# A change to a kernel

A Trainium2 kernel in Tile. Each change is traced through the code before it is run; then its result is given, and at the end why.

## The inputs

From the reference program:

~~~python
D_MODEL = 1024
BATCH = 1
SEQ = 1024
DEPTH = 2
N_A = DEPTH // 2
N_B = DEPTH - N_A
CHUNK = 128
D_GATE = D_MODEL
N_GROUPS = 8
GROUP_DIM = D_GATE // N_GROUPS
N_HEADS = 8
HEAD_DIM = 64
V_DIM = 2 * HEAD_DIM
QK_WIDTH = N_HEADS * 2 * HEAD_DIM
V_WIDTH = N_HEADS * V_DIM
Q_BLOCK = 128
D_FF = int(math.ceil(8 * D_MODEL / 3 / 256) * 256)
EPS = 1e-6
kernel_name = "yoco_gmlp_diffattn_alibi_swiglu"
_drawn_inputs = setup_inputs
def setup_inputs(seed: int = 0) -> dict:
    key = jax.random.key(seed)
    ks = jax.random.split(key, 20)
    f32 = jnp.float32
    def w(k, shape, fan_in):
        return jax.random.normal(k, shape, f32) * (fan_in ** -0.5)
    def gain(k, shape):
        return 1.0 + 0.05 * jax.random.normal(k, shape, f32)
    return {
        "x": jax.random.normal(ks[0], (BATCH, SEQ, D_MODEL), f32),
        "a_norm": gain(ks[1], (N_A, D_MODEL)),
        "a_w_in": w(ks[2], (N_A, D_MODEL, 2 * D_GATE), D_MODEL),
        "a_v_norm": gain(ks[3], (N_A, D_GATE)),
        "a_w_sp": w(ks[4], (N_A, N_GROUPS, CHUNK, CHUNK), CHUNK),
        "a_b_sp": 1.0 + 0.1 * jax.random.normal(ks[5], (N_A, N_GROUPS, CHUNK), f32),
        "a_w_out": w(ks[6], (N_A, D_GATE, D_MODEL), D_GATE),
        "ffn_norm": gain(ks[7], (DEPTH, D_MODEL)),
        "ffn_w_gu": w(ks[8], (DEPTH, D_MODEL, 2 * D_FF), D_MODEL),
        "ffn_w_down": w(ks[9], (DEPTH, D_FF, D_MODEL), D_FF),
        "kv_norm": gain(ks[10], (D_MODEL,)),
        "kv_w": w(ks[11], (D_MODEL, QK_WIDTH + V_WIDTH), D_MODEL),
        "b_norm": gain(ks[12], (N_B, D_MODEL)),
        "b_w_q": w(ks[13], (N_B, D_MODEL, QK_WIDTH), D_MODEL),
        "b_lambda": 0.1 * jax.random.normal(ks[14], (N_B, 4, HEAD_DIM), f32),
        "b_subln": gain(ks[15], (N_B, V_DIM)),
        "b_w_o": w(ks[16], (N_B, V_WIDTH, D_MODEL), V_WIDTH),
        "final_norm": gain(ks[17], (D_MODEL,)),
    }
def setup_inputs(seed=0):
    import zlib
    import numpy as np
    out = dict(_drawn_inputs(seed))
    spreads = {}
    factors = {'b_norm': 2.912}
    for name, (base, spread) in spreads.items():
        noise = np.random.default_rng([zlib.crc32(name.encode()), seed]).standard_normal(out[name].shape)
        drawn = base * np.exp(spread * noise) if base else spread * noise
        out[name] = __import__('jax').numpy.asarray(drawn.astype(out[name].dtype))
    for name, factor in factors.items():
        out[name] = (out[name] * factor).astype(out[name].dtype)
    return out
~~~

## The kernel

This version passes the check below. Parts that the changes do not touch are left out, as marked.

~~~python
import math
from contextlib import ExitStack, contextmanager
import concourse.bass as bass
import concourse.tile as tile
from concourse import mybir
from concourse.masks import make_identity
from concourse._compat import with_exitstack
F32 = mybir.dt.float32
F32R = mybir.dt.float32r
BF16 = mybir.dt.bfloat16
AF = mybir.ActivationFunctionType
ALU = mybir.AluOpType
PSUM = bass.MemoryType.PSUM
P = 128
D = 1024
S = 1024
KD = D // P
NT = S // P
# ... lines 19 to 26 left out
class Tensor:
# ... lines 28 to 33 left out
    def _keep(self, i):
        if self.kept is not None:
            self.kept.append(i.ins)
        return i
    @staticmethod
    def note(store, name, i):
        store.setdefault(name, []).append(i.ins)
    @contextmanager
    def keep(self, store, name):
        before = self.kept
# ... lines 44 to 47 left out
    def order(self, store, names):
        line = [i for n in names for i in store[n]]
        info = mybir.DependencyInfo(mybir.DependencyClass.NoSync, mybir.DependencyReason.DATA)
        for a, b in zip(line, line[1:]):
            self.tc.add_manual_dep(b, a.name, info, reason="order of issue")
@with_exitstack
def trunk(ctx, tc, out, x, a_norm, w_z, w_u, gv, w_spT, b_sp, w_out, ffn_norm, w_gu, w_down,
          kv_norm, w_k, w_v, b_norm, w_q, b_lambda, b_subln, w_o, final_norm):
    nc = tc.nc
    V, A, G = nc.vector, nc.scalar, nc.gpsimd
    T = Tensor(tc, nc.tensor)
    def pool(stack, name, bufs=1, **kw):
        return stack.enter_context(tc.tile_pool(name=name, bufs=bufs, reuse_waits="tile", **kw))
    def right(stack, name, bufs=1):
        return pool(stack, name, bufs, side="right")
    const = ctx.enter_context(tc.tile_pool(name="const", bufs=1))
# ... lines 64 to 70 left out
    mhalf = const.tile([P, 1], F32, name="mhalf")
    V.memset(mhalf, -0.5)
# ... lines 73 to 75 left out
    A.activation(junk[:, :1], mhalf, AF.Gelu_apprx_tanh)
# ... lines 77 to 91 left out
    def rstd_of(ss, scale, name):
# ... lines 93 to 95 left out
        G.tensor_tensor(r, m, mhalf, op=ALU.pow)
        return r
    HALF = (slice(0, 512), slice(512, 1024))
    marks = {}
    class Norm:
        def __init__(self, c, acc, sq):
            self.c, self.n, self.acc, self.sq, self.parts = c, c.stop - c.start, acc, sq, []
        def add(self, x, last=False):
            part = self.acc if not self.parts else self.sq()
            A.activation(part, x[:, self.c], AF.Square)
            if not self.parts or last == "part":
                self.parts.append(part)
            else:
                return (V if last else G).tensor_tensor(self.acc, self.acc, part, op=ALU.add)
        def finish(self, col, row, name=None):
            nt = self.n // P
            with T.keep(line, name and name + ("col",)):
                for j in range(nt):
                    for i, p in enumerate(self.parts):
                        T.matmul(col[:, j:j + 1], p[:, j * P:j * P + P], mean, start=i == 0, stop=i == len(self.parts) - 1)
            m = sm.tile([P, 4], F32, name="nm4")
            i = V.tensor_scalar(m[:, :nt], col[:, :nt], EPS, None, ALU.add)
# ... lines 118 to 124 stand in the diff
            return r
    def scale(x, c, row, gain=None):
        n = c.stop - c.start
        if gain is None:
            return V.tensor_tensor(x[:, c], x[:, c], row[:, :n], op=ALU.mult)
        return V.scalar_tensor_tensor(x[:, c], x[:, c], gain, row[:, :n], ALU.mult, ALU.mult)
    def split(hi, lo, src):
        A.copy(hi, src)
        return V.tensor_tensor(lo, src, hi.bitcast(F32), op=ALU.subtract)
    def new_hT(*pools):
        hi, lo = [], []
        for h in range(2):
            hp = pools[h % len(pools)]
            hi.append(hp.tile([P, KD, 512], F32R, name="hT_hi", tag="hT"))
            lo.append(hp.tile([P, KD, 512], F32R, name="hT_lo", tag="hT"))
        return hi, lo
    class Pieces:
        def __init__(self, raw_pool, raw_tag, w_pools, pattern):
            self.raw, self.raw_tag, self.w, self.pattern, self.n = raw_pool, raw_tag, w_pools, pattern, 0
        def __call__(self, ap, gain=None, raw=None, parts=1):
# ... lines 145 to 151 left out
            lo = p.tile([P, 1024], F32R, name="w_lo")
            if gain is None:
                for i in range(parts):
                    c = slice(i * 1024 // parts, (i + 1) * 1024 // parts)
                    split(hi[:, c], lo[:, c], raw[:, c])
            elif gain.shape[1] == 2:
                for k in range(2):
                    c = slice(k * 512, k * 512 + 512)
                    A.activation(hi[:, c], raw[:, c], AF.Copy, scale=gain[:, k:k + 1])
                    i = V.scalar_tensor_tensor(lo[:, c], raw[:, c], gain[:, k:k + 1], hi[:, c].bitcast(F32), ALU.mult, ALU.subtract)
                    T.note(line, ("vlo", self.n), i)
            else:
                v = raw.rearrange("p (k c) -> p k c", c=P)
                G.tensor_tensor(v, v, gain.unsqueeze(2).broadcast_to([P, KD, P]), op=ALU.mult)
                for i in range(parts):
                    c = slice(i * 1024 // parts, (i + 1) * 1024 // parts)
                    split(hi[:, c], lo[:, c], raw[:, c])
            return hi, lo
    def mm3(ps, terms, name=None):
# ... lines 171 to 176 left out
    line = {}
    def proj_rows(mmp, hT, get_piece, ncb, post, name, skip=0):
        hi, lo = hT
        for cb in range(ncb):
            ws = [get_piece(cb, kp) for kp in range(4)]
            for t in range(0 if cb else skip, NT):
# ... lines 183 to 185 left out
                for k in range(KD):
                    wh, wl = ws[k // 2]
                    cs = slice((k % 2) * 512, (k % 2) * 512 + 512)
                    terms.append(((hi[h][:, k, c], lo[h][:, k, c]), (wh[:, cs], wl[:, cs])))
                mm3(ps, terms, (name, cb, t))
                post(cb, t, ps)
    x_v = x.rearrange("(k p) s -> k p s", p=P)
    out_v = out.rearrange("(k p) s -> k p s", p=P)
    fgains = []
    xscr = [tc.dram_tile([NT, P, D], F32, name=f"xscr{i}") for i in range(4)]
    ascr = [tc.dram_tile([7, NF // 2, P, 512], F32, name=f"ascr{i}") for i in range(2)]
    vscr = tc.dram_tile([H, P, NT, 2 * P], F32R, name="vscr")
    oscr = tc.dram_tile([2, P, H, S], F32R, name="oscr")
# ... lines 199 to 207 stand in the diff
            hi, lo = {}, {}
            early_at = "T3" if layer else "T4"
            for n in ("B11", "B21", "T1", "T2", "B22", "T3", "T4"):
# ... lines 211 to 217 stand in the diff
                    A.copy(near, src)
                A.copy(hi[n][:, k], src)
                src = src if near is None else near
                T.note(line, ("lo", layer, n, k), V.tensor_tensor(lo[n][:, k], src, hi[n][:, k].bitcast(F32), op=ALU.subtract))
            h0, h1 = HALF
            def difference(name, to, a, b):
                T.note(line, ("d", layer) + name, (V if name == ("T2", 3) else G).tensor_tensor(to, a, b, op=ALU.subtract))
                return to
            sources = {
                "B11": lambda k: entry.scale(k, 0), "B21": lambda k: entry.scale(k + 4, 0), "B22": lambda k: entry.scale(k + 4, 1),
                "T1": lambda k: difference(("T1", k), xt[k][:, h0], entry.scale(k, 1), xt[k][:, h0]),
                "T2": lambda k: difference(("T2", k), xt[k][:, h0], xt[k + 4][:, h1], xt[k][:, h0]),
                "T3": lambda k: difference(("T3", k), xt[k][:, h1], xt[k + 4][:, h1], xt[k][:, h1]),
                "T4": lambda k: difference(("T4", k), xt[k][:, h0], xt[k + 4][:, h0], xt[k][:, h0])}
# ... lines 232 to 236 left out
            with tc.high_priority(offset=AHEAD):
                for n in ("B11", "B21", "B22", "T1", "T2"):
                    for k in range(4):
                        put(n, k, sources[n](k), stage() if n[0] == "T" else None)
            if layer:
                names = [("scale", 1, 0, k) for k in range(KD)] + [("lo", 1, n, k) for n in ("B11", "B21") for k in range(4)]
                for i, m in zip((3, 7, 11, 14, 17), range(3, KD)):
                    names.insert(i, ("sum", 1, 1, m))
                T.order(line, names)
            else:
                T.order(line, [("outlo", 2, 0), ("sum", 0, 0, 0), ("sum", 0, 0, 1), ("outlo", 2, 1), ("sum", 0, 0, 2), ("sum", 0, 0, 3), ("outlo", 2, 2)])
                wl = lambda i: ("outlo", 6, i)
                sc = lambda k: ("scale", 0, 0, k)
# ... lines 250 to 257 stand in the diff
                    T.note(line, name, split(w[:, 0], w[:, 1], src))
                    return w
                near = stage().rearrange("p (k c) -> p k c", c=P)[:, :src.shape[1]]
                A.copy(near, src)
                A.copy(w[:, 0], src)
                T.note(line, name, V.tensor_tensor(w[:, 1], near, w[:, 0].bitcast(F32), op=ALU.subtract))
                return w
            def multiply(ps, w, b, start, name):
                for k in range(4):
                    with T.keep(line, name + (k,)):
                        T.matmul(ps, w[:, 0, k], hi[b][:, k], start=start and k == 0, stop=False, skip_group_check=not start)
                        T.matmul(ps, w[:, 0, k], lo[b][:, k], start=False, stop=False, skip_group_check=not start)
                        T.matmul(ps, w[:, 1, k], hi[b][:, k], start=False, stop=k == 3, skip_group_check=not start)
# ... lines 271 to 274 left out
            def sums(j, gu):
                raw = (raw1 if n_raw[0] % 2 else raw0).tile([P, 2, 2, 4, P], F32, name="graw")
                n_raw[0] += 1
                nc.sync.dma_start(out=raw.rearrange("p a b k c -> p (a b k c)"), in_=w_gu[layer, j, gu])
                a11, a12, a21, a22 = raw[:, 0, 0], raw[:, 0, 1], raw[:, 1, 0], raw[:, 1, 1]
                s4, s3, s2, s1 = (sp.tile([P, 4, P], F32, name=n) if j or not gu else early[:, i]
                                  for i, n in enumerate(("S4", "S3", "S2", "S1")))
                T.note(line, ("S1", layer, j, gu), G.tensor_tensor(s1, a21, a22, op=ALU.add))
                T.note(line, ("S2", layer, j, gu), G.tensor_tensor(s2, s1, a11, op=ALU.subtract))
                T.note(line, ("S3", layer, j, gu), G.tensor_tensor(s3, a11, a21, op=ALU.subtract))
                return a11, a12, a22, s1, s2, s3, s4
            def sum4(j, gu, a12, s2, s4):
                T.note(line, ("S4", layer, j, gu), G.tensor_tensor(s4, a12, s2, op=ALU.subtract))
            def store(j, g, u, place=None):
                (G if j else V).tensor_tensor(g, g, u, op=ALU.mult)
                if place is not None:
                    nc.sync.dma_start(out=ascr[place, j], in_=g)
            def store_sums(j, a11, a12, a21, a22, room):
                s1, s2, s3, s4 = room
                for to, x, y, op_, place in ((s1, a12, a22, ALU.add, 1), (s2, s1, a11, ALU.subtract, 2), (s3, a11, a12, ALU.subtract, 4),
                                             (s4, a21, s2, ALU.subtract, 3)):
                    G.tensor_tensor(to, x, y, op=op_)
                    nc.sync.dma_start(out=ascr[place, j], in_=to)
            def unit(gu, res):
                def product(ps, src, b, start):
                    multiply(ps, weight(src, ("w", layer, 0, gu, b)), b, start, (layer, 0, gu, b))
                a11, a12, a22, s1, s2, s3, s4 = sums(0, gu)
                sum4(0, gu, a12, s2, s4)
                SRC[gu] = {"T3": s3, "T4": a22}
                Z, Y, X = (p.tile([P, 512], F32, name="mm") for p in mmp)
                product(X, a11, "B11", True)
                c11 = snap(f"c11{gu}", X, 2 - gu)
                yield
                product(Y, a12, "B21", True)
                T.note(line, ("c11", layer, 0, gu), V.tensor_tensor(c11, c11, Y, op=ALU.add))
                yield
                product(Y, s4, "B22", True)
                c12 = snap(f"c12{gu}", Y)
                yield
                product(Z, s1, "T1", True)
                c22 = snap(f"c22{gu}", Z)
# ... lines 316 to 324 stand in the diff
            SUMS, SRC = {}, {}
            def finer(n):
                src = [xt[k + (4 if n == "B21" else 0)][:, h0] for k in range(4)]
                halves = lambda t: t.rearrange("p (k c) -> p k c", k=2)
                names = iter(("c211", "c121", "c210", "c211"))
                f, o = {}, {}
                def room(i):
                    f[i] = halves(xt[i][:, h1] if n == "B21" else op.tile([P, 512], F32, name=next(names)))
                def total(i, x, y):
                    for k in range(2):
# ... lines 335 to 341 stand in the diff
                    room(i)
                total(0, lambda k: src[k][:, q1], lambda k: src[k][:, q0])
                total(2, lambda k: src[k + 2][:, q1], lambda k: src[k][:, q1])
                total(1, lambda k: src[k + 2][:, q1], lambda k: f[0][:, k])
                if n == "T4":
                    parts(0)
                room(3)
                total(3, lambda k: src[k + 2][:, q0], lambda k: f[1][:, k])
                for i in range(n == "T4", 4):
                    parts(i)
                q = lambda k, c: (hi[n][:, k, c], lo[n][:, k, c])
                SUMS[n] = {1: q(slice(0, 2), q0), 2: q(slice(2, 4), q0), 3: q(slice(2, 4), q1), 5: o[0], 6: o[1], 7: o[2], 4: o[3]}
            class Finer:
                def __init__(self, j, n, ag, au, ends):
# ... lines 356 to 359 left out
                    self.s1 = ps["s1"].tile([P, 2, P], F32, name="s1")
                    G.tensor_tensor(self.s1, a21, a22, op=ALU.add)
                    w = weight(ag, ("w", layer, j, n, 1))
                    self.w = {1: w[:, :, 0:2], 2: w[:, :, 2:4]}
                    G.tensor_tensor(a21, a11, a21, op=ALU.subtract)
                    G.tensor_tensor(a11, self.s1, a11, op=ALU.subtract)
                    G.tensor_tensor(a12, a12, a11, op=ALU.subtract)
                def weights(self, i):
                    if i == 5:
                        self.w[5] = weight(self.s1, ("w", layer, self.j, self.n, 5))
# ... lines 370 to 372 left out
                def mul(self, i):
                    ps, start = self.ps[i], i == 1 or i == 2 and self.n == "B21"
# ... lines 375 to 381 left out
            def pair(j):
                c0, c1 = slice(0, 256), slice(256, 512)
                A_ = [sums(j, gu) for gu in range(2)]
                Z, X = ([mmp[i].tile([P, 512], F32, name="mm") for _ in range(n)] for i, n in ((0, 1), (2, 2)))
                W = mmp[0].tile([P, 2, 256], F32, name="mm")
                Z.append(mmp[0].tile([P, 512], F32, name="mm"))
                def product(ps, src, b, gu, start):
                    multiply(ps, weight(src, ("w", layer, j, gu, b)), b, start, (layer, j, gu, b))
                def add(c, ps):
                    V.tensor_tensor(c, c, ps, op=ALU.add)
                (a11g, a12g, a22g, s1g, s2g, s3g, s4g), (a11u, a12u, a22u, s1u, s2u, s3u, s4u) = A_
                product(X[0], a11g, "B11", 0, True)
                c11g = snap("c110", X[0], 2)
                product(Z[0], s1g, "T1", 0, True)
                c22g = snap("c220", Z[0])
                sum4(j, 0, a12g, s2g, s4g)
                product(X[0], s2g, "T2", 0, False)
                c12g = snap("c120", X[0])
                product(X[1], a11u, "B11", 1, True)
                c11u = snap("c111", X[1])
                product(X[0], s3g, "T3", 0, False)
                add(c22g, X[0])
                product(Z[0], s4g, "B22", 0, False)
                add(c12g, Z[0])
                product(Z[1], s1u, "T1", 1, True)
                c22u = snap("c221", Z[1])
                sum4(j, 1, a12u, s2u, s4u)
# ... lines 409 to 414 stand in the diff
                fb = Finer(j, "T4", a22g, a22u, (X[0][:, c0], X[1][:, c0]))
                x = fb.mul(1)
                fb.mul(2)
                c21g = snap("c210", X[0])
                add(c21g[:, c0], x)
                product(X[1], s2u, "T2", 1, False)
                c12u = snap("c121", X[1])
                c21u = op.tile([P, 512], F32, name="c211")
                if j == 1:
                    names = [("d", layer, "T4", 3), ("f", layer, "B21")] + [(s, layer, 1, 0) for s in ("S1", "S2", "S3")]
                    T.order(line, names + [("S1", layer, 1, 1), ("S4", layer, 1, 0), ("f", layer, "T4")])
                for f, cg, cu in ((fa, c11g, c11u), (fb, c21g, c21u)):
# ... lines 427 to 438 left out
                product(X[1], s3u, "T3", 1, False)
                add(c22u, X[1])
                for f, cg, cu in ((fa, c11g, c11u), (fb, c21g, c21u)):
                    f.weights(7)
                    x = f.mul(7)
                    if f is fa:
                        both = cu.rearrange("p (i c) -> p i c", i=2)
                        V.tensor_tensor(both, both, x.unsqueeze(1).broadcast_to([P, 2, 256]), op=ALU.add)
# ... lines 447 to 456 left out
                product(Z[1], s4u, "B22", 1, False)
# ... lines 458 to 463 left out
            for b in ("B11", "B21", "B22", "T1", "T2"):
                for gu in range(2):
                    with tc.high_priority(offset=2 * AHEAD):
                        next(first[gu])
                    names += [(layer, 0, gu, b, k) for k in range(4)]
            for n, at in zip(("col", "row"), ((1, "B11", 0), (1, "B11", 2)) if layer else ((1, "B11", 1), (1, "B11", 3))):
                names.insert(names.index((layer, 0, *at)) + 1, (f"x{layer}", 1, n))
            T.order(line, names)
            for n in ("T3", "T4"):
                ws = [weight(SRC[gu][n], ("w", layer, 0, gu, n)) for gu in range(2)]
                if n == early_at:
                    hi[n] = ps[n].tile([P, 4, 512], F32R, name=n + "h", tag="early")
                for k in range(4):
                    put(n, k, sources[n](k), stage())
                for gu in range(2):
# ... lines 479 to 496 stand in the diff
            c21 = op.tile([P, 512], F32, name="c210")
            A.activation(c21, X, AF.Silu)
            store(0, c11, d11, 0)
            store(0, c22, d22, 6)
            store(0, c12, d12)
            store(0, c21, X1, 5)
            d21 = op.tile([P, 512], F32, name="c211")
            store_sums(0, c11, c12, c21, c22, (d22, d12, d11, d21))
            for j in range(1, NF // 2):
                pair(j)
    class Steps:
        def __init__(self, half, *parts):
# ... lines 509 to 524 left out
    def ffn_down(layer, ascr, xscr, ending):
        half = NF // 2
        with ExitStack() as st:
# ... lines 528 to 532 left out
            if layer:
# ... lines 534 to 536 left out
                w2_p, a0_p = home(pool, "w2"), home(pool, "a0")
# ... lines 538 to 540 left out
            else:
                w2_p, a0_p, w2b_p, a0b_p = (home(pool, n) for n in ("w2", "a0", "w2b", "a0b"))
# ... lines 543 to 548 left out
            W2 = Steps(half, (w2_p, "w2", 5), (w2b_p, "w2b", 6))
# ... lines 550 to 558 left out
            def split(p, src, name, o=None):
                o = p.tile([P, 2, 512], F32R, name="cut") if o is None else o
                A.copy(o[:, 0], src)
                T.note(line, name + ("lo",), V.tensor_tensor(o[:, 1], src, o[:, 0].bitcast(F32), op=ALU.subtract))
                return o
            def operands(acts, ws, name, keep=()):
                return [(split(ca_p, acts[i], name, *keep[2 * i:2 * i + 1]), split(cw_p, ws[i], name, *keep[2 * i + 1:2 * i + 2]))
                        for i in range(half)]
            def multiply(ps, ops, start, c=slice(0, 512), whole=None, name=None):
                n = len(ops)
                whole = n if whole is None else whole
                order = [(i, m) for i in range(whole) for m in range(4)] + [(i, m) for m in range(4) for i in range(whole, n)]
                for at, (i, m) in enumerate(order):
# ... lines 572 to 577 left out
            def product(ps, acts, ws, start, name, then=None, whole=None):
                name = ("product", layer, name)
                ops = operands(acts, ws, name)
                if then is not None:
                    to, x, y = then
                    for i in range(half):
                        s = V.tensor_tensor(to[i], x[i], y[i], op=ALU.subtract)
                        T.order({0: [line[name + ("lo",)][2 * i + 1], s.ins]}, [0])
                multiply(ps, ops, start, whole=whole, name=name)
            def add(ps, half, cb, c=slice(0, 512), after=None, name=None):
                for m in range(4):
                    d = xt[cb * 4 + m][:, half * 512 + c.start:half * 512 + c.stop]
                    i = V.tensor_tensor(d, d, ps[m][:, c], op=ALU.add)
                    if name:
                        T.note(line, ("add", layer, name, m), i)
                    if after:
                        after(cb * 4 + m)
# ... lines 595 to 602 left out
            with tc.issue_after(load(A0, act(2)).ins):
                xt = new_x(xscr)
            add(X, 0, 0)
            Z = four(psp[1])
# ... lines 607 to 616 left out
            note = lambda half, q=None: lambda k: end.add(half, k, q)
            add(Z, 0, 1, after=note(0), name=3)
            Y = four(psp[1])
            product(Y, A0, W4, True, 4, (W4, W4, W2))
            T.order({0: line["add", layer, 3, 0] + line["product", layer, 4, "lo"][2:3]}, [0])
            add(Y, 0, 0, after=note(0))
# ... lines 623 to 625 left out
            add(X, 1, 1, after=note(1), name=5)
            keep = []
            if layer:
                for p, name, n in ((w2_p, "w2", 2), (w2b_p, "w2b", 3), (a0_p, "a0", 2), (a0b_p, "a0b", 3), (w3_p, "w3", 5), (more_p, "more", 1)):
# ... lines 630 to 632 left out
            T.order({0: line["add", layer, 5, 0] + line["operands", layer, "lo"][2 + 2 * layer:3 + 2 * layer]}, [0])
# ... lines 634 to 638 left out
            for q, c in enumerate(end.cols):
                multiply(X, ops, False, c, 0 if q else half - 3, ("down", layer, q))
                add(X, 1, 0, c, note(1, q), ("last", q))
# ... lines 642 to 645 left out
            if layer:
                def adds(q):
                    x, a = ([(n, m) for m in range(4)] for n in (("add", 1, ("last", q)), ("acc", 1, q)))
# ... lines 649 to 651 left out
                for k in range(5, NT):
                    at = names.index(("gscale", 1, 0, k - 2))
                    names[at:at] = [("acc", 1, q, k) for q in range(2)]
                T.order(line, names)
                T.order(line, [("operands", 1, "lo")] + adds(0) + adds(1))
                first = line["dscale", 1]
                T.order({0: line["acc", 1, 1, 2] + first[:2] + line["down", 1, 2, "mean"] + first[2:] + line["dscale", 2]}, [0])
            return xt
    class Ending:
        def __init__(self, xt, pool, psum, place, layer, cols, spill=None, gain=None):
# ... lines 662 to 666 left out
            acc = pool.tile([P, 2, 512], F32, name="acc", tag="acc", bufs=1)
            sq = self.sq = lambda: pool.tile([P, 512], F32, name="sq", tag="sq")
            self.norms, self.rows = [Norm(HALF[0], acc[:, 0], sq)], {}
            for c in cols:
                self.norms.append(Norm(slice(512 + c.start, 512 + c.stop), acc[:, 1, c], lambda n=c.stop - c.start: sq()[:, :n]))
        def add(self, half, k, q=None):
            norms = self.norms[1:] if half else self.norms[:1]
            for j in range(len(norms)) if q is None else [q]:
                n = norms[j]
                if self.spill is not None:
                    marks["spill"] = nc.sync.dma_start(out=self.spill[k, :, n.c], in_=self.xt[k][:, n.c]).ins
                last = half and (k == 3 or len(self.cols) > 1 and k < 4)
                i = n.add(self.xt[k], "part" if k == 3 and q and q == len(self.cols) - 1 else last)
                if half and i:
                    T.note(line, ("acc", self.layer, j, k), i)
            if half == 0 and k == 3:
                marks["first"] = marks.get("spill")
        def finish(self, i):
            banks = (1, 2) if i == 1 and self.spill is None else (0, 3)
            cp, self.rows[i] = (self.psum[b].tile([P, 512], F32, name="dn", tag="d") for b in banks)
            self.norms[i].finish(cp, self.rows[i], ("down", self.layer, i))
        def pregain(self, i, ks):
            for k in ks:
                x = self.xt[k][:, self.norms[i].c]
                A.activation(x, x, AF.Copy, scale=self.gain[:, k:k + 1])
        def scale(self, i):
            c, row = self.norms[i].c, self.rows[i]
# ... lines 694 to 701 left out
            for k in range(NT):
                x = self.xt[k][:, c]
                to = x if y is None else y[:, k]
                if k in own:
                    T.note(line, ("gscale", self.layer, i, k), G.tensor_tensor(to, x, near[:, :n], op=ALU.mult))
                elif self.gain is None:
                    V.tensor_tensor(to, x, row[:, :n], op=ALU.mult)
                else:
                    T.note(line, ("dscale", i), V.scalar_tensor_tensor(to, x, self.gain[:, k:k + 1], row[:, :n], ALU.mult, ALU.mult))
                if self.spill is None:
                    if y is None:
                        nc.sync.dma_start(out=out_v[k, :, c], in_=to)
                    elif k % 2:
                        nc.sync.dma_start(out=out_v[k - 1:k + 1, :, c].rearrange("k p s -> p k s"), in_=y[:, k - 1:k + 1])
    class Entry:
        def __init__(self, layer, xt, norms, spill, col, row):
            self.layer, self.xt, self.norms, self.spill, self.col, self.row = layer, xt, norms, spill, col, row
            self.n, self.rows, self.names = [0, 0], {}, []
        def post(self, h, m, ps):
            x = self.xt[m]
# ... lines 722 to 730 stand in the diff
        def scale(self, k, h):
            T.note(line, ("scale", self.layer, h, k), scale(self.xt[k], HALF[h], self.rows[h], fgains[self.layer][:, k:k + 1]))
            return self.xt[k][:, HALF[h]]
    first = ExitStack()
    with ExitStack() as front:
        hp = [right(front, f"hT{h}", 2) for h in (1, 0)][::-1]
        rowp = pool(first, "row0", 2, space=PSUM)
        mmp = pool(front, "mm0", 4, space=PSUM)
        scp = pool(front, "sc0", 1, space=PSUM)
        hT = new_hT(*hp)
        zp = pool(front, "z", 2)
        gp = pool(front, "gmlp")
# ... lines 743 to 746 left out
        rawp = pool(front, "raw0", 3)
# ... lines 748 to 754 left out
        warm = scp.tile([P, 4, 2, P], F32, name="sc")
# ... lines 756 to 758 left out
        norms = [Norm(HALF[h], tp.tile([P, 512], F32, name=f"acc{h}", tag=("vh", "vl")[h]), sq) for h in range(2)]
        wz = []
        for k in range(KD):
            load_x(k, 0)
            if k == 0:
                ag = col(a_norm, KD, "ag")
# ... lines 765 to 767 left out
        for k in range(KD):
            norms[0].add(xt[k])
        rz, rrow = [], gp.tile([P, S], F32, name="rrow")
        def rows_of(h):
            c, r = (rowp.tile([P, 512], F32, name="row") for _ in range(2))
            rz.append(norms[h].finish(c, r))
            A.copy(rrow[:, HALF[h]], r)
        rows_of(0)
        for k in range(KD):
            load_x(k, 1)
            split_x(k, 1)
            norms[1].add(xt[k])
        bspb = bcast(gp, b_sp, "bspb")
        gvc = col(gv, KD, "gvc")
        fgains += [col(ffn_norm[layer], KD, f"fgain{layer}") for layer in range(2)]
        wsp_raw = rawp.tile([P, 1024], F32, name="raw")
        nc.sync.dma_start(out=wsp_raw, in_=w_spT)
        for g in range(H):
            gs = slice(g * P, g * P + P)
            G.affine_select(out=wsp_raw[:, gs], in_=wsp_raw[:, gs], pattern=[[1, P]],
                            compare_op=ALU.is_ge, fill=0.0, base=0, channel_multiplier=-1)
        sp = gp.tile([P, H, 2, P], F32R, name="sp")
        split(sp[:, :, 0], sp[:, :, 1], wsp_raw.rearrange("p (g c) -> p g c", c=P))
        z = [zp.tile([P, 4, D], F32, name="z") for _ in range(2)]
        def spatial(h):
            for g in range(H):
# ... lines 794 to 796 left out
                split(vh, vl, z[h][:, :, gs])
                ps = scp.tile([P, 4, 2, P], F32, name="sc")
# ... lines 799 to 801 left out
                V.scalar_tensor_tensor(z[h][:, :, gs], ps[:, :, 0], gvc[:, g:g + 1], bspb[:, gs].unsqueeze(1).broadcast_to([P, 4, P]),
# ... lines 803 to 819 left out
        for k in range(KD):
            wh, wl = wz[k // 2]
            cs = slice((k % 2) * 512, (k % 2) * 512 + 512)
            for t in range(4):
# ... lines 824 to 826 left out
                T.matmul(pss[t], hT[1][0][:, k, c], wh[:, cs], start=False, stop=k == KD - 1)
# ... lines 828 to 831 left out
        def both_halves(w, act, post):
            order = (4, 5, 6, 7, 0, 1, 2, 3)
            kept = {}
            for h in range(2):
                for n, m in enumerate(order if not h else (3, 2, 1, 0, 7, 6, 5, 4)):
# ... lines 837 to 840 left out
                    mm3(ps, [((wh[:, k * P:k * P + P], wl[:, k * P:k * P + P]), (act[0][h][:, k], act[1][h][:, k]))
                             for k in range(KD)])
                    post(h, m, ps)
        def post_u(h, g, ps):
# ... lines 845 to 848 left out
            G.tensor_tensor(z[h][:, :, gs], z[h][:, :, gs], u.rearrange("p (j c) -> p j c", c=P), op=ALU.mult)
        both_halves(w_u, hT, post_u)
        A.activation(junk[:, :1], z[1][:, 0, S - P:S - P + 1], AF.Silu)
# ... lines 852 to 857 left out
        norms = [Norm(HALF[h], tp.tile([P, 512], F32, name=f"acc{h}", tag=("vh", "vl")[h]), sq) for h in range(2)]
        tr = lambda h: rowp.tile([P, 512], F32, name="row")
        to_ffn = Entry(0, xt, norms, xscr[0], tr, tr)
# ... lines 861 to 865 left out
        def operands(name, left, right_):
            ops = []
            for i in range(4):
                o = [wp.tile([P, 2, 512], F32R, name=n) for n in ("w_hi", "w_lo")]
                for t, src in zip(o, (left[i], right_[i])):
                    T.note(line, ("outlo", name, i), split(tokens(t[:, 0]), tokens(t[:, 1]), src))
                ops.append(o)
            return ops
        def product(ps, ops, start, name, whole=4):
            order = [(i, m) for i in range(whole) for m in range(4)] + [(i, m) for m in range(4) for i in range(whole, 4)]
            for at, (i, m) in enumerate(order):
# ... lines 877 to 882 left out
        def four():
            s = scp.tile([P, 2, 512], F32, name="sc")
# ... lines 885 to 893 left out
        def combine(engine, to, x, y, op=ALU.subtract, after=None):
            for i in range(4):
                o = engine.tensor_tensor(to[i], x[i], y[i], op=op)
                if engine is G:
                    T.note(line, "outsum", o)
                if after is not None:
                    T.order({0: line["outlo", after, i][-1:] + [o.ins]}, [0])
        X = [mmp.tile([P, 512], F32, name="mm") for _ in range(4)]
# ... lines 902 to 904 left out
        Y = four()
        product(Y, ops, True, 1, 2)
        combine(G, b4, b[1], b[0])
        combine(G, a4, a[1], a[3], ALU.add)
        ops = operands(2, a4, b4)
        combine(G, a[1], a[0], a[1])
        whole(Y, 0, 0)
        Z = four()
        product(Z, ops, True, 2)
        combine(V, a[0], a4, a[0], after=2)
        combine(V, b[0], b[3], b4, after=2)
# ... lines 916 to 918 left out
        combine(G, a4, a[2], a[0])
        combine(G, b[1], b[3], b[1])
# ... lines 921 to 923 left out
        combine(G, b[3], b[2], b[0])
        T.order(line, ["outsum"])
# ... lines 926 to 935 left out
        for i, n in enumerate(("col", "row")):
            names.insert(names.index(("out", 5, 1 + i)) + 1, ("x0", 0, n))
# ... lines 938 to 943 left out
    with ExitStack() as mid:
        hp = (pool(mid, "hTa", 2), right(mid, "hTb", 2))
        wq_p = right(mid, "wqk", 4)
        kvg = col(kv_norm, KD, "kvg")
        bg = col(b_norm, KD, "bg")
        with ExitStack() as att:
# ... lines 950 to 953 left out
            with ExitStack() as st:
# ... lines 955 to 958 left out
                for h in range(2):
                    with tc.high_priority(offset=h * AHEAD // 2):
                        for k in range(KD):
                            split(xn[0][h][:, k], xn[1][h][:, k], xt[k][:, HALF[h]])
                def post_v(cb, t, ps):
                    vt = tp.tile([P, 4, 2, P], F32R, name="vt")
                    split(vt[:, :, 0], vt[:, :, 1], ps.rearrange("p (h c) -> p h c", c=P))
                    G.dma_start(out=vscr[cb * 4:cb * 4 + 4, :, t].rearrange("h p c -> p h c"), in_=vt.rearrange("p h a c -> p h (a c)"))
                def v_piece(cb, kp):
                    with tc.issue_after(marks["spill" if cb else "first"]):
# ... lines 969 to 975 left out
                T.order(line, steps + [("v", 0, 2, 0)])
                T.order({0: line["operands", 0, "lo"][4:22] + line["vlo", 3]}, [0])
# ... lines 978 to 984 left out
            G.dma_start(out=lam4[:, :256], in_=b_lambda.partition_broadcast(P))
# ... lines 986 to 997 left out
            def proj_stream():
                for h in range(H):
                    K = [kp_.tile([P, S], F32R, name=f"K{m}") for m in range(2)]
# ... lines 1001 to 1004 left out
                    for part in range(4):
# ... lines 1006 to 1009 left out
                        for k in range(KD):
# ... lines 1011 to 1013 left out
                            T.matmul(ps, wl[:, ks], xn[0][half][:, k], start=False, stop=(k == KD - 1))
                            if k < KD - 1:
                                yield
                        q = [qp.tile([P, 2, 512], F32R, name=f"Q{m}") for m in range(2)] if kind else None
                        for m in range(2):
# ... lines 1019 to 1022 left out
                            else:
                                A.activation(q[m][own, 0], ps[own], AF.Copy, scale=0.125)
                                V.scalar_tensor_tensor(q[m][own, 1], ps[own], 0.125, q[m][own, 0].bitcast(F32), ALU.mult, ALU.subtract)
                                if h < H - 1:
                                    G.dma_start(out=q[m][oth], in_=q[m][own])
# ... lines 1028 to 1034 left out
            def get_w(h, kind):
                if h < H and (h, kind) not in weights:
                    src, g = ((w_k, kvg), (w_q, bg))[kind]
                    with tc.issue_after(marks["spill"]):
                        weights[h, kind] = piece(src[h], g)
                return weights.get((h, kind))
# ... lines 1041 to 1043 left out
            def bias_of(h):
                if biases[h] is None:
                    bias = xs.tile([P, S], F32, name="bias", tag="xs")
                    if h == 0:
                        with tc.issue_after(marks["pow"]):
                            G.iota(bias, pattern=[[1, S]], base=P - S, channel_multiplier=-1, allow_small_or_imprecise_dtypes=True)
                        G.affine_select(out=bias[:, S - P:], in_=bias[:, S - P:], pattern=[[-1, P]], compare_op=ALU.is_ge,
                                        fill=-BIG, base=0, channel_multiplier=1)
                        G.tensor_scalar(bias, bias, 0.5, None, ALU.mult)
                    else:
                        G.tensor_scalar(bias, biases[h - 1], 0.5, None, ALU.mult)
                    biases[h] = bias
                return biases[h]
            class Block:
# ... lines 1058 to 1063 left out
                        Block.shared[h, self.half] = (op.tile([P, 4, P], F32, name="on"), sm.tile([P, 4], F32, name="s0"),
                                                      sm.tile([P, 4], F32, name="so"))
                    self.on4, self.s0, self.so = Block.shared[h, self.half]
                def scores(self, m):
# ... lines 1068 to 1077 left out
                    if m == 0:
                        self.s1 = sm.tile([P, 1], F32, name="s1", tag="s_s1")
                    acc = self.s1 if m else self.s0[:, qq:qq + 1]
                    if self.half:
                        Em = xs.tile([P, S], F32, name="E", tag="xs")
# ... lines 1083 to 1085 left out
                    for a, b in cuts:
                        n = max(b - a, 256)
                        ps = scp.tile([P, 512], F32, name="sc")
# ... lines 1089 to 1091 left out
                        V.tensor_tensor_reduce(out=Em[:, a:b], in0=ps[:, :b - a], in1=bias[:, S - L + a:S - L + b],
# ... lines 1093 to 1095 left out
                    A.activation(Em[:, :L], Em[:, :L], AF.Exp, scale=-1.0, bias=nm, accum_out=acc)
                    self.E[m] = Em
                def combine(self):
                    L, qq, E = self.L, self.qq, self.E
                    cc = sm.tile([P, 1], F32, name="cc", tag="s_cc")
                    V.reciprocal(self.s1, self.s1)
                    V.scalar_tensor_tensor(cc, self.s0[:, qq:qq + 1], nlam, self.s1, ALU.mult, ALU.mult)
# ... lines 1103 to 1130 left out
                def norm(self):
# ... lines 1132 to 1136 left out
                    G.tensor_tensor(r, e2, mhalf.broadcast_to([P, 4]), op=ALU.pow)
                    for qq in range(4):
                        A.activation(on4[:, qq], on4[:, qq], AF.Copy, scale=r[:, qq:qq + 1])
                def output(self, direct=None):
# ... lines 1141 to 1151 left out
                    if self.h < H - 1:
                        G.dma_start(out=oscr[0, :, self.h, hs], in_=oh)
                        G.dma_start(out=oscr[1, :, self.h, hs], in_=ol)
# ... lines 1155 to 1189 left out
            with tc.manual_schedule(engines=MANUAL):
# ... lines 1191 to 1200 left out
                for i, (h, qb) in enumerate(blocks):
                    if (h, qb) in ((H - 2, 2), (H - 2, 6)):
                        wo_a[0].append(piece(w_o[0, qb // 4]))
                    if (h, qb) == (H - 2, 5):
                        for n in range(2):
                            o_a.append(hp[0].tile([P, 4, S], F32R, name=f"oa{n}", tag="hT"))
                        for n in range(8):
                            G.dma_start(out=o_a[n % 2][:, n // 2], in_=oscr[n % 2, :, n // 2])
                    if (h, qb) == (H - 1, 0):
                        for n in range(2):
                            o_b.append(hp[1].tile([P, 4, S], F32R, name=f"ob{n}", tag="hT"))
                    if (h, qb) == (H - 1, 3):
                        for n in range(2):
                            G.dma_start(out=o_b[n][:, 0:3], in_=oscr[n, :, 4:7])
# ... lines 1215 to 1243 left out
            for h in range(2):
                for m in range(KD):
# ... lines 1246 to 1251 left out
            acc = qp.tile([P, 2, 512], F32, name="acc", tag="Q0")
            sq = lambda: qp.tile([P, 512], F32, name="sq", tag="Q1")
            norms = [Norm(HALF[h], acc[:, h], sq) for h in range(2)]
            to_ffn = Entry(1, xt, norms, xscr[3], lambda h: trp.tile([P, 512], F32, name="tr"),
                           lambda h: po_p.tile([P, 512], F32, name="po"))
            names = []
            for h in range(2):
                if h:
                    with T.keep(line, ("x1", "last")):
                        prev.output()
                    names.append(("x1", "last"))
                for m in range(KD):
# ... lines 1264 to 1278 left out
    fg = col(final_norm, KD, "fg")
    ffn_down(1, ascr[1], xscr[3], lambda *a: Ending(*a, 1, [slice(0, 256), slice(256, 512)], gain=fg))
def _layout(i):
# ... lines 1282 to 1285 left out
    def cols(w):
        n = w.shape[1] // P
        return w.reshape(KD, P, n, P).transpose(2, 1, 0, 3).reshape(n, P, 1024)
    a = {k: np.asarray(v) for k, v in i.items()}
    kv = a["kv_w"]
    r = {
        "x": a["x"][0].T, "a_norm": a["a_norm"][0].reshape(KD, P).T, "w_z": rows(a["a_w_in"][0][:, 1024:]),
        "w_u": cols(a["a_w_in"][0][:, :1024]), "gv": a["a_v_norm"][0].reshape(KD, P).T,
        "w_spT": a["a_w_sp"][0].transpose(2, 0, 1).reshape(P, 1024), "b_sp": a["a_b_sp"][0].reshape(1024),
        "w_out": a["a_w_out"][0].reshape(KD, P, 1024), "ffn_norm": a["ffn_norm"].reshape(2, KD, P).transpose(0, 2, 1),
        "w_gu": a["ffn_w_gu"].reshape(2, KD, P, 2, 2, NF // 2, P).transpose(0, 5, 3, 2, 4, 1, 6).reshape(2, NF // 2, 2, P, 2048),
        "w_down": a["ffn_w_down"].reshape(2, NF, P, 1024),
        "kv_norm": a["kv_norm"].reshape(KD, P).T, "w_k": cols(kv[:, :1024]), "w_v": rows(kv[:, 1024:]),
        "b_norm": a["b_norm"][0].reshape(KD, P).T, "w_q": cols(a["b_w_q"][0]),
        "b_lambda": a["b_lambda"][0].reshape(256), "b_subln": a["b_subln"][0].reshape(P, 1),
        "w_o": rows(a["b_w_o"][0]), "final_norm": a["final_norm"].reshape(KD, P).T,
    }
    return {k: np.ascontiguousarray(v) for k, v in r.items()}
def kernel(**inputs):
# ... lines 1305 to 1310 left out
    out = nc.dram_tensor("out_y", (D, S), F32, kind="ExternalOutput").ap()
# ... lines 1312 to 1314 left out
    return r.results[0]["out_y"].T.reshape(1, S, D)
~~~

## The check

Each version is built for the chip and then run in the instruction-level simulator with its race detector on. The run must end, and the outputs must be finite and agree with the reference within bounds. A version can fail by a data race, a semaphore race, a deadlock, NaN or inf, wrong values, a read of memory that it has not written, or a refusal by the build. The simulator fills memory that was never written with NaN and refuses most reads of bytes that still belong to an earlier tile. Tile gives a tile its slot at its first write; tiles of one tag take their slots in the order in which the code first writes them, while other ready work may be reordered; a deadlock over slots is found when the kernel is built. The race detector takes semaphore waits and drains, with what follows from them, as order. Queue order serves between TensorE's matmuls and transposes, except in the row-tile case below; on another engine it does not order a compute instruction's write after an earlier compute instruction's read, whatever the distance. It also counts as data races, when nothing orders them, two engines on one PSUM bank and 32-partition quadrant, reads included; two matmuls from different row tiles of one tiling mode into one bank and quadrant; and two Pool instructions in which different Q7 cores both read or both write the same 16 partitions, the cores being counted from each operand's start partition. A wait on an engine's compute instruction covers its earlier compute instructions. Most reads of SBUF or PSUM bytes last written under another tensor's name are refused, padding included.

## Change 1, to the kernel above

~~~diff
--- before.py
+++ after.py
@@ -118,7 +118,10 @@
             if name:
                 T.note(line, name + ("mean",), i)
             r = sm.tile([P, 4], F32, name="nr4")
-            marks["pow"] = G.tensor_tensor(r[:, :nt], m[:, :nt], mhalf.broadcast_to([P, nt]), op=ALU.pow).ins
+            i = G.tensor_tensor(r[:, :nt], m[:, :nt], mhalf.broadcast_to([P, nt]), op=ALU.pow)
+            marks["pow"] = i.ins
+            if name:
+                T.note(line, name + ("pow",), i)
             with T.keep(line, name and name + ("row",)):
                 for j in range(nt):
                     T.transpose(row[:, j * P:j * P + P], r[:, j:j + 1].broadcast_to([P, P]), ident)
@@ -199,9 +202,9 @@
     def ffn_up(entry, layer, ascr):
         with ExitStack() as st:
             xt = entry.xt
-            order = (("B11", "T1", "raw0", "raw1", "T2", "T3", "B22", "w1"), ("T4", "s", "B21", "S", "s1"))
+            order = (("B11", "T1", "raw0", "raw1", "T2", "T3", "B22", "w1"), ("T4", "S", "s", "B21", "s1"))
             if layer:
-                order = (("w1", "raw1", "raw0", "B11", "T1", "T2", "T3", "B21", "S"), ("T4", "s", "B22", "w2", "s1"))
+                order = (("w1", "raw1", "raw0", "B11", "T1", "T2", "T3", "B21", "S", "B21l"), ("T4", "s", "B22", "w2", "s1"))
             ps = {n: (pool, right)[side](st, f"g{n}{layer}", {"w1": 5 if layer else 6, "w2": 2}.get(n, 1)) for side in range(2) for n in order[side]}
             w1, op, sp, raw1, raw0 = (ps[n] for n in ("w1", "s", "S", "raw1", "raw0"))
             mmp = [pool(st, f"gmm{n}{layer}", 2, space=PSUM) for n in "ZYX"]
@@ -211,7 +214,7 @@
                 p = ps[n]
                 if n != early_at:
                     hi[n] = p.tile([P, 4, 512], F32R, name=n + "h")
-                lo[n] = p.tile([P, 4, 512], F32R, name=n + "l")
+                lo[n] = ps.get(n + "l", p).tile([P, 4, 512], F32R, name=n + "l")
             early = ps[early_at].tile([P, 4, 4, P], F32, name="early", tag="early")
             def put(n, k, src, near=None):
                 if near is not None:
@@ -250,8 +253,8 @@
                 sm_ = lambda m: ("sum", 0, 1, m)
                 b = lambda n, k: ("lo", 0, n, k)
                 T.order(line, [wl(0), wl(1), sm_(4), sm_(5), sc(0), sm_(6), sc(1), sm_(7), sc(2), sc(3), wl(2), wl(3), sc(4), sc(5),
-                               b("B11", 0), b("B11", 1), sm_(0), sc(6), b("B11", 2), sm_(1), sc(7), b("B11", 3), sm_(2),
-                               b("B21", 0), sm_(3), b("B21", 1), ("acc", 0, 1), b("B21", 2), b("B21", 3)])
+                               b("B11", 0), b("B11", 1), sm_(0), b("B11", 2), sm_(1), b("B11", 3), sm_(2), sm_(3), sc(6),
+                               ("sqsum", 0, 1, 7), b("B21", 0), ("sqsum", 0, 1, 8), b("B21", 1), sc(7), b("B21", 2), b("B21", 3)])
             def weight(src, name):
                 w = (ps["w2"] if layer and name[-1] == "B22" else w1).tile([P, 2, *src.shape[1:]], F32R, name="wg")
                 if name[1] == layer and name[2] == 0 and name[-1] not in ("T3", "T4"):
@@ -316,9 +319,9 @@
                 T.note(line, ("c12", layer, 0, gu), V.tensor_tensor(c12, c12, Z, op=ALU.add))
                 yield
                 product(X, s2, "T2", False)
-                V.tensor_tensor(c12, c12, X, op=ALU.add)
+                T.note(line, ("c12b", layer, 0, gu), V.tensor_tensor(c12, c12, X, op=ALU.add))
                 multiply(X, (yield), "T3", False, (layer, 0, gu, "T3"))
-                V.tensor_tensor(c22, c22, X, op=ALU.add)
+                T.note(line, ("c22", layer, 0, gu), V.tensor_tensor(c22, c22, X, op=ALU.add))
                 multiply(X, (yield), "T4", False, (layer, 0, gu, "T4"))
                 res += [c11, c12, X, c22]
                 yield
@@ -335,7 +338,7 @@
                         T.note(line, ("f", layer, n), G.tensor_tensor(f[i][:, k], x(k), y(k), op=ALU.subtract))
                 def parts(i):
                     t = xs.tile([P, 2, 2, 256], F32R, name="fine", tag="xs")
-                    split(t[:, 0], t[:, 1], f[i])
+                    T.note(line, ("fine", layer), split(t[:, 0], t[:, 1], f[i]))
                     o[i] = t[:, 0], t[:, 1]
                 q0, q1 = slice(0, 256), slice(256, 512)
                 for i in range(3):
@@ -409,6 +412,7 @@
                 if j == 1:
                     finer("B21")
                     finer("T4")
+                    T.order({0: line["c22", layer, 0, 1] + line["fine", layer]}, [0])
                 fa = Finer(j, "B21", a12g, a12u, (W[:, 0], W[:, 1]))
                 add(c11g[:, c0], fa.mul(1))
                 add(c11g[:, c0], fa.mul(2))
@@ -479,18 +483,23 @@
                     first[gu].send(ws[gu])
             sc, lo_, w = (lambda k: ("scale", layer, 1, k)), (lambda n, k: ("lo", layer, n, k)), (lambda n, gu: ("w", layer, 0, gu, n))
             c11_, c12_ = (lambda gu: ("c11", layer, 0, gu)), (lambda gu: ("c12", layer, 0, gu))
-            names = [w("B22", 0), w("B22", 1), sc(4), sc(5), lo_("B22", 0), sc(6), sc(7), lo_("B22", 1), sc(0), c11_(0), lo_("B22", 2), sc(1),
-                     lo_("B22", 3), c11_(1), sc(2), sc(3), w("T1", 0), lo_("T1", 0), lo_("T1", 1), w("T1", 1), lo_("T1", 2), lo_("T1", 3), w("T2", 0)]
-            names += [lo_("T2", k) for k in range(3)] + [("d", layer, "T2", 3), lo_("T2", 3), w("T2", 1), c12_(0), c12_(1)]
-            for n in ("T3", "T4"):
-                names += [w(n, 0), w(n, 1)] + [lo_(n, k) for k in range(4)]
+            names = [w("B22", 0), w("B22", 1), sc(4), sc(5), lo_("B22", 0), c11_(0), sc(6), lo_("B22", 1), sc(7), lo_("B22", 2), sc(0),
+                     lo_("B22", 3), sc(1), c11_(1), sc(2), sc(3), w("T1", 0), lo_("T1", 0), lo_("T1", 1), w("T1", 1), lo_("T1", 2), lo_("T1", 3), w("T2", 0),
+                     lo_("T2", 0), ("d", layer, "T2", 3), lo_("T2", 1), w("T2", 1), lo_("T2", 2), lo_("T2", 3), c12_(0), c12_(1), w("T3", 0), w("T3", 1),
+                     ("c12b", layer, 0, 0), lo_("T3", 0), lo_("T3", 1), ("c12b", layer, 0, 1), lo_("T3", 2), lo_("T3", 3), w("T4", 0), w("T4", 1),
+                     lo_("T4", 0), lo_("T4", 1), ("c22", layer, 0, 0), lo_("T4", 2), lo_("T4", 3), ("c22", layer, 0, 1)]
             T.order(line, names)
-            names = [("S4", layer, 0, 0)] + [(f"S{i}", layer, 0, 1) for i in (1, 2, 3, 4)]
+            g_, u_ = ([(f"S{i}", layer, 0, gu) for i in (1, 2, 3, 4)] for gu in range(2))
+            a_ = [("sqsum", layer, 1, i) for i in range(2, 7)]
+            if layer:
+                names = g_ + [a_[0], u_[0], a_[1], u_[1], a_[2], u_[3], a_[3], u_[2], a_[4]]
+            else:
+                names = [("x0", 0, "pow"), g_[0], g_[1], a_[0], g_[2], a_[1], a_[2], g_[3], u_[0], u_[1], u_[3], a_[3], a_[4], u_[2]]
             names += [("d", layer, "T1", k) for k in range(4)] + [("d", layer, "T2", k) for k in range(3)]
             names += [("d", layer, n, k) for n in ("T3", "T4") for k in range(4)]
             T.order(line, names)
             if not layer:
-                T.order({0: line["outsum"][:12] + line["S1", 0, 0, 0]}, [0])
+                T.order({0: line["outsum"][-1:] + line["x0", 0, "pow"]}, [0])
             (c11, c12, X, c22), (d11, d12, X1, d22) = g, u
             for c in (c11, c22, c12):
                 A.activation(c, c, AF.Silu)
@@ -722,9 +731,9 @@
             T.note(line, ("sum", self.layer, h, m), V.tensor_tensor(x[:, HALF[h]], x[:, HALF[h]], ps, op=ALU.add))
             nc.sync.dma_start(out=self.spill[m, :, HALF[h]], in_=x[:, HALF[h]])
             self.n[h] += 1
-            i = self.norms[h].add(x, last=self.n[h] == KD)
-            if self.n[h] == KD:
-                T.note(line, ("acc", self.layer, h), i)
+            i = self.norms[h].add(x, last=self.n[h] >= KD - h)
+            if i:
+                T.note(line, ("sqsum", self.layer, h, self.n[h]), i)
         def finish(self, h):
             self.rows[h] = self.row(h)
             self.norms[h].finish(self.col(h), self.rows[h], (f"x{self.layer}", h))
~~~

### Trace

1. Hunks in order.
 a. `Norm.finish`: the GpSimd `pow` is also noted as `name + ("pow",)`.
 b. `ffn_up` pools: in layer 0 `S` moves before `s` and `B21` on the right. Layer 1 gains a left pool `B21l` after `S`.
 c. `lo[n]` comes from `ps.get(n + "l", p)`.
 d. The layer 0 Vector order list changes; `("acc", 0, 1)` gives way to `("sqsum", 0, 1, 7)` and `8`.
 e. Names `c12b` and `c22` are noted.
 f. `fine` splits are noted, and ordered after `c22` at j = 1.
 g. The Vector and GpSimd lists of pair 0 are rewritten; the outsum link becomes `line["outsum"][-1:]` to `("x0", 0, "pow")`.
 h. `Entry.post`: `last=self.n[h] >= KD - h`, with each add noted as `sqsum`.

2. Hunk h: which engine takes each add? On the first call `self.parts` is empty, so `add` appends and returns None, and `if i:` skips the note. For h = 0, n = 2..7 have `last` False and run on G; n = 8 runs on V. For h = 1, n = 2..6 run on G; n = 7 and 8 run on V. So `a_ = range(2, 7)` names five GpSimd adds, and 7 and 8 on the Vector list are both Vector adds. V may read `self.acc` after G wrote it: a tile access, for which Tile emits the semaphore. `last` is a bool, so the `last == "part"` branch stays off.

3. Are all keys present when `T.order` indexes them? `finish` passes `("x0", 0)`, so `("x0", 0, "pow")` exists once half 0 finishes; the list `("x0", 0, n)` inserted in the out projection puts that before `ffn_up`. `c12b` is noted in the step that issues T2 and `c22` in the send that issues T3, both before the list is built. `("acc", 0, 1)` loses its printed user; `("acc", 1, q)` in `adds` is noted by `Ending.add`, whose keys have four elements or are built there. Whether a left-out line names the old three-element key cannot be read.

4. Pools. `lo["B21"]` in layer 1 is `[P, 4, 512]` F32R, 8 KiB, moved out of `B21`, which keeps hi at 8 KiB. The left total is unchanged. No other key matches `n + "l"`: `B11l`, `T1l` and the rest are absent, so they fall back to `p`. `S` holds four tags of 2 KiB, 8 KiB in all; the layer 0 reorder keeps the right total.

5. Can the layer 0 Vector list of hunk d cycle? It runs sm_(3), sc(6), sqsum 7, B21 0, sqsum 8, B21 1, sc(7), B21 2, B21 3. B21 k reads `entry.scale(k + 4, 0)`: B21 2 needs sc(6), B21 3 needs sc(7), and both stand earlier. sqsum 7 needs G's add 6, which follows sm_(1), the sixth half-1 sum (order 4,5,6,7,0,1). sqsum 8 needs the eighth, sm_(3). Both stand earlier.

6. The layer 0 GpSimd list: last outsum, pow of half 0, S1_0, S2_0, add 2, S3_0, adds 3 and 4, S4_0, S1_1, S2_1, S4_1, adds 5 and 6, S3_1. S2 reads s1 and S4 reads s2; both precede. S4_1 before S3_1 is harmless, as they are separate slices of `early`. Does pow feed an outsum? Outsums combine the operands a and b; pow reads half-0 sums, which come after products. No return edge.

7. Does an add wait for something that waits for it? sc(0) on V needs pow of half 0; before it stand wl(0), wl(1), sm_(4), sm_(5), none needing a half-0 row. Adds 2..6 wait for S1_0 and later for raw1. The half-1 sums free PSUM through V and do not need the adds; the Square tiles queue up behind them, on ScalarE. The remaining question is whether `S`, `raw0`, `raw1` or `T4` overlie the acc or sq tiles, since that would close a loop. In layer 0 `T4` is 16 KiB and `S` follows at 16 to 24 KiB from the right edge, the span of `hT1` (two tiles of 16 KiB). The acc tiles are in `tp`, a different pool. `raw0` and `raw1` keep their places, 32 to 48 KiB into the left group. The placement of later front pools is left out.

8. Layer 1: G runs S1_0..S4_0, then add 2, S1_1, add 3, S2_1, add 4, S4_1, add 5, S3_1, add 6. `raw1` and `raw0` stand 20 to 36 KiB into the left group, where `hTa` may have lain; `hTa` frees with the last matmuls that read it, which wait for no add. `S` now begins 8 KiB lower than before, 108 rather than 116 KiB, the other 8 KiB of `B21` going above it. The acc and sq live in `qp`, whose base is unseen. No printed line shows an overlap.

9. PE in layer 0: x0 half-1 col goes after (gu 1, B11, 1) and row after (gu 1, B11, 3), ahead of B21. The col needs sqsum 8, which stands on V before anything needing B21 products. c11(0) needs product B21 of gate 0, whose lo tiles V finished before. sc(k) of half 1 needs the row, whose pow follows add 6 and sqsum 8. This closes.

10. Pair 0 tail. d(T2, 3) on V now follows lo T2 0. It overwrites `xt[3][:, h0]`, read by the ScalarE copies of T1 3; lo T1 3 stands earlier, and Tile tracks that write after read. w(T2, 1) in layer 1 is the eighth `w1` tile of five slots and reuses B21 0, already multiplied. w(T3, 1) reuses T1 0, and w(T4, 1) reuses T2 0. c12b(0) needs T2 gate 0, whose lo's are done. c22(0) needs all lo T3, earlier, and X read by c12b(0), earlier. Staging follows code order: w T4 0, w T4 1, lo T4 0..3.

11. `fine`: c22 of gate 1, then eight splits in code order. `room(3)` reuses `c211` after `parts(0)`, and G's T4 differences already follow S4 of pair 1. Nothing that c22 needs waits for a `fine` split.

12. Weighing: arithmetic and operands are unchanged except one add moved from G to V, which is legal on SBUF. The new edges only constrain order, so the single real exposure is a build-time deadlock: G's S sums placed before the squares' adds, should their slots overlie the norm's tiles. Step 7's pool places and the add-free release of the projection buffers speak against it, though some placements are unseen. The forecast is a pass, the riskiest access being sqsum 7 on V of the acc that G wrote, closed by Tile's dependency.

Verdict before the run: it passes the check (chance of passing: 79 in 100).

### Result

The version passed the check. It also gave the right result on a Trainium2 chip.

## Why change 1 passed

A near version deadlocked:

~~~text
DeadlockException: Deadlock detected!
Tile graw_14870 (needed by I-14871, InstDMACopy from kernel.py::281) is waiting for a slot of tag 'graw' (without tag= or offset=, a tile's tag is its name) of pool 'graw11' (bufs=1); all of that tag's slots are held by graw_14569.
Tile graw_14861 (needed by I-14862, InstDMACopy from kernel.py::281) is waiting for a slot of tag 'graw' (without tag= or offset=, a tile's tag is its name) of pool 'graw01' (bufs=1); all of that tag's slots are held by graw_14539.
Tile sq_14124 (needed by I-14125, InstActivation from kernel.py::105) is waiting for a slot of tag 'Q1' of pool 'q' (bufs=2); all of that tag's slots are held by sq_14088, sq_14106.
[cut]
~~~

From that version to this one:

~~~diff
--- before.py
+++ after.py
@@ -255,5 +255,5 @@
                 T.order(line, [wl(0), wl(1), sm_(4), sm_(5), sc(0), sm_(6), sc(1), sm_(7), sc(2), sc(3), wl(2), wl(3), sc(4), sc(5),
                                b("B11", 0), b("B11", 1), sm_(0), b("B11", 2), sm_(1), b("B11", 3), sm_(2), sm_(3), sc(6),
-                               ("acc", 0, 1, 7), b("B21", 0), ("acc", 0, 1, 8), b("B21", 1), sc(7), b("B21", 2), b("B21", 3)])
+                               ("sqsum", 0, 1, 7), b("B21", 0), ("sqsum", 0, 1, 8), b("B21", 1), sc(7), b("B21", 2), b("B21", 3)])
             def weight(src, name):
                 w = (ps["w2"] if layer and name[-1] == "B22" else w1).tile([P, 2, *src.shape[1:]], F32R, name="wg")
@@ -491,5 +491,5 @@
             T.order(line, names)
             g_, u_ = ([(f"S{i}", layer, 0, gu) for i in (1, 2, 3, 4)] for gu in range(2))
-            a_ = [("acc", layer, 1, i) for i in range(2, 7)]
+            a_ = [("sqsum", layer, 1, i) for i in range(2, 7)]
             if layer:
                 names = g_ + [a_[0], u_[0], a_[1], u_[1], a_[2], u_[3], a_[3], u_[2], a_[4]]
@@ -734,5 +734,5 @@
             i = self.norms[h].add(x, last=self.n[h] >= KD - h)
             if i:
-                T.note(line, ("acc", self.layer, h, self.n[h]), i)
+                T.note(line, ("sqsum", self.layer, h, self.n[h]), i)
         def finish(self, h):
             self.rows[h] = self.row(h)
~~~

The sums that `Entry.post` notes need a key no one else writes. `T.note` appends to a list, and `T.order` chains all a name holds. `Ending.add` notes `("acc", self.layer, j, k)`. The near version noted the Entry adds as `("acc", self.layer, h, self.n[h])`, so layer 1 keys such as `("acc", 1, 1, 5)` held an early Entry add and a late Ending add.

`ffn_up(1)` orders its list before the second note exists. `ffn_down(1)` then reads the merged lists: `names[at:at] = [("acc", 1, q, k) for q in range(2)]`, put just before `("gscale", 1, 0, k - 2)`. For k = 6, `T.order` chains the early and late adds of q = 0, then those of q = 1, so the early half-1 add of q = 1 waits for the late `Ending` add of q = 0. That late add squares the output of the layer 1 FFN, and that FFN needs the early add for its norm: a cycle.

The message fits. The waiting `sq` tile of tag `Q1` is the layer 1 Entry's square, and both slots are held by squares whose adds likely never issue. `graw11` and `graw01` can stay stuck because pair 0 still reads its raw tiles in steps that wait for the norm, such as the T4 weight from `a22`; for gate 1 the layer 1 GpSimd list also interleaves the S sums with those adds. It does not name the manual edges.

`T.note(line, ("sqsum", self.layer, h, self.n[h]), i)` keeps the two sets apart. The rule comes from the code of `note` and `order`; the deadlock, from the message. Tile stopped while building, so nothing reached a chip.

The trace in hindsight. No single step decided it; steps 5, 6, 9 and 10 rightly close the order lists, but the name clash was never tested. Step 12 is false: "the single real exposure is a build-time deadlock: G's S sums placed before the squares' adds, should their slots overlie". A second exposure was the key: under `acc` the order edges alone deadlock, with no change of slots. Step 12 also counts one add moved from G to V; `Entry.post` serves both layers, so it is one in each, two in all. Step 3 saw that `Ending.add` notes four-element `acc` keys, and did not ask whether the new name meets them. Steps 7 and 8 rested on unseen pool places; the pass settles that they close no loop, and that no left-out line needs the old `("acc", 0, 1)`. The recounted tile sizes, 108 and 116 KiB and the `w1` reuse hold.

To carry over. When a change notes instructions under a name in a store shared by the whole kernel, look for every other writer and every later `T.order` reader of that exact key, in both layers, since an appended list silently ties early instructions to late ones.
